# A change to a kernel

A Trainium2 kernel in Tile. Each change is traced through the code before it is run; then its result is given, and at the end why.

## The inputs

From the reference program:

~~~python
D_MODEL = 1024
BATCH = 1
SEQ = 2048
DEPTH = 1
N_META = 16
D_SSM = D_MODEL // 2
D_POOL = D_MODEL - D_SSM
SSM_GROUP = 16
SSM_GROUPS = D_SSM // SSM_GROUP
SSM_STATE = 64
POOL_WINDOWS = (2, 4, 8, 16)
POOL_GROUPS = len(POOL_WINDOWS)
POOL_GROUP_DIM = D_POOL // POOL_GROUPS
D_FF = ((8 * D_MODEL // 3 + 255) // 256) * 256
STEP_MIN = 1e-3
STEP_MAX = 1e-1
EPS = 1e-6
_first_inputs = first_inputs
_narrow_inputs = first_inputs
CHUNK = 64
D_MIX = D_MODEL
D_ATT = D_MIX // 2
N_ATT_HEADS = 8
ATT_HEAD_DIM = D_ATT // N_ATT_HEADS
LEFT_CHUNKS = 8
BAND = (LEFT_CHUNKS + 1) * CHUNK
REL_CLIP = 128
D_GLA_V = D_MIX - D_ATT
N_GLA_HEADS = 4
D_GLA_K = D_GLA_V // 2
GLA_HEAD_K = D_GLA_K // N_GLA_HEADS
GLA_HEAD_V = D_GLA_V // N_GLA_HEADS
GLA_LOW_RANK = 16
GLA_TAU = 16.0
D_PLE = 256
LN_EPS = 1e-5
RMS_EPS = 1e-6
DEEPNORM_ALPHA = (2.0 * DEPTH) ** 0.25
DEEPNORM_BETA = (8.0 * DEPTH) ** -0.25
D_IN_PROJ = 4 * D_ATT + 2 * D_GLA_K + 2 * D_GLA_V + GLA_LOW_RANK
def setup_inputs(seed=0):
    out = dict(first_inputs(seed))
    for name, value in second_inputs(seed + 1).items():
        if name != "x":
            out[name + "_2"] = value
    return out
def setup_inputs(seed=0):
    import zlib
    import numpy as np
    out = dict(_drawn_inputs(seed))
    spreads = {}
    factors = {}
    for name, (base, spread) in spreads.items():
        noise = np.random.default_rng([zlib.crc32(name.encode()), seed]).standard_normal(out[name].shape)
        drawn = base * np.exp(spread * noise) if base else spread * noise
        out[name] = __import__('jax').numpy.asarray(drawn.astype(out[name].dtype))
    for name, factor in factors.items():
        out[name] = (out[name] * factor).astype(out[name].dtype)
    return out
~~~

## The kernel

This version passes the check below. Parts that the changes do not touch are left out, as marked.

~~~python
from contextlib import ExitStack
import concourse.bass as bass
import concourse.tile as tile
from concourse import mybir
F32 = mybir.dt.float32
F32R = mybir.dt.float32r
I32 = mybir.dt.int32
AF = mybir.ActivationFunctionType
ALU = mybir.AluOpType
PSUM = bass.MemoryType.PSUM
D = 1024
KT = 8
S = 2048
NMETA = 16
L = S + NMETA
BLOCKS = ((0, 400), (400, 384), (784, 384), (1168, 384), (1552, 256), (1808, 256))
NBLK = len(BLOCKS)
NB = 400
T = 8
NCH = L // T
NCR = S // T
# ... lines 22 to 24 left out
NFF = 22
EPS = 1e-6
LN_EPS = 1e-5
# ... lines 28 to 30 left out
class Build:
# ... lines 32 to 35 left out
    def tt(self, o, x, y, op, eng=None):
        return (eng or self.dve).tensor_tensor(out=o, in0=x, in1=y, op=op)
    def ts(self, o, x, s1, op0, s2=None, op1=None, eng=None):
        kw = {} if op1 is None else {"op1": op1}
        (eng or self.dve).tensor_scalar(out=o, in0=x, scalar1=s1, scalar2=s2, op0=op0, **kw)
    def stt(self, o, x, s, y, op0, op1):
        return self.dve.scalar_tensor_tensor(out=o, in0=x, scalar=s, in1=y, op0=op0, op1=op1)
    def fn(self, o, x, func, **kw):
        return self.act.activation(out=o, in_=x, func=func, **kw)
    def load(self, o, i):
        self.nc.sync.dma_start(out=o, in_=i)
    def store(self, o, i):
        self.nc.scalar.dma_start(out=o, in_=i)
    def rstd(self, p, ps, n, scale, eps, name, bufs=1, keep=None):
        v = (keep or p).tile([128, n], F32, tag=name, name=name, bufs=bufs)
        self.ts(v, ps, scale, ALU.mult, eps, ALU.add)
        return self.rsqrt(p, v, n)
    def rsqrt(self, p, v, n):
        y = p.tile([128, n], F32, tag="rs_y", name="rs_y")
        self.fn(y, v, AF.Abs_reciprocal_sqrt)
        t = p.tile([128, n], F32, tag="rs_t", name="rs_t")
        self.tt(t, y, y, ALU.mult)
        self.stt(t, t, -0.5, v, ALU.mult, ALU.mult)
        self.stt(v, t, 1.5, y, ALU.add, ALU.mult)
        return v
    def load_raw(self, wp, src, shape, keep=None, eng=None):
        if keep is not None and keep is self.fin:
            raw = keep.tile(shape, F32, tag=f"wr{shape[1]}", name="wr", bufs=1)
        else:
            raw = wp.tile(shape, F32, tag="wr", name="wr", bufs=2)
        self.load(raw, src)
        return raw, wp, shape, keep, eng
    def split_w(self, raw, wp, shape, keep=None, eng=None):
        if shape[1] == 2 and not keep:
            t = self.w2.tile([128, 2, 2, 128], F32R, tag="w2", name="w2")
            hi, lo = t[:, 0], t[:, 1]
            self.fn(hi, raw, AF.Copy)
            self.tt(lo, raw, hi.bitcast(F32), ALU.subtract, eng=eng or self.pool)
# ... lines 74 to 80 stand in the diff
                    ctx.enter_context(self.tc.issue_after(i.ins))
            return self.split_in(raw, keep or wp, shape, bufs, n, eng)
    def split_in(self, raw, p, shape, bufs, n, eng):
        hi = p.tile(shape, F32R, tag="wh" + n, name="wh", bufs=bufs)
        self.fn(hi, raw, AF.Copy)
        lo = p.tile(shape, F32R, tag="wl" + n, name="wl", bufs=bufs)
        self.tt(lo, raw, hi.bitcast(F32), ALU.subtract, eng=eng or self.pool)
# ... lines 88 to 103 stand in the diff
                    for m in range(n - 16 and 16, n):
                        yield a[src][m], sh, None, None
                else:
                    for i in range(4):
                        yield a[src][i // 2, i % 2], [128, 4, n], None, None
        def gate(m, keep=None):
            yield a["w_ple_gate_2"][m], sh, keep, self.dve if m % 2 else None
            yield a["w_ple_2"][m], [128, 2, 128], keep, self.dve
        for b in range(4):
            for m in range(8):
                yield a["w_out_2"][m], sh, None, self.dve if m % 2 else None
                if b == 3 and m >= 3:
                    yield from gate(m, self.fin)
            for m in range(8 if b < 3 else 3):
                yield from gate(m)
    def get_w(self, ahead=1):
        def more():
            d = next(self.w_all, None)
            if d is not None:
                self.w_raw.append(self.load_raw(self.wp, *d))
            return bool(self.w_raw)
        while len(self.w_next) < 1 + ahead and (self.w_raw or more()):
            self.w_next.append(self.split_w(*self.w_raw.pop(0)))
        if not self.w_raw:
            more()
        return self.w_next.pop(0)
    def mm3(self, ps, hi, lo, xh, xl, first=True, last=True):
        n = len(hi)
        for k in range(n):
            self.pe.matmul(ps, lhsT=hi[k], rhs=xh[k], start=(first and k == 0), stop=False)
            self.pe.matmul(ps, lhsT=hi[k], rhs=xl[k], start=False, stop=False)
            self.pe.matmul(ps, lhsT=lo[k], rhs=xh[k], start=False, stop=(last and k == n - 1))
    def tree(self, p, sq, n, eng, tag):
        t4 = p.tile([128, 4, n], F32, tag=tag + "4", name="t4")
        eng.tensor_tensor(out=t4, in0=sq[:, 0:4], in1=sq[:, 4:8], op=ALU.add)
        eng.tensor_tensor(out=t4[:, 0:2], in0=t4[:, 0:2], in1=t4[:, 2:4], op=ALU.add)
        t1 = p.tile([128, n], F32, tag=tag + "1", name="t1")
        eng.tensor_tensor(out=t1, in0=t4[:, 0], in1=t4[:, 1], op=ALU.add)
        return t1
    def run(self):
        tc, a = self.tc, self.a
# ... lines 145 to 151 stand in the diff
                                    ("gg_d", [512, S], F32), ("gv_d", [S, 528], F32), ("mix_d", [D, S], F32)):
                setattr(self, name, dram.tile(shape, dt, name=name))
            const = self.const = ctx.enter_context(tc.tile_pool(name="const", bufs=1))
            self.vec = {}
# ... lines 156 to 164 left out
    def phase_mix(self):
# ... lines 166 to 177 left out
        with ExitStack() as ctx:
            sp = self.sp = ctx.enter_context(tc.tile_pool(name="ssm", bufs=1))
            psx = self.psx = ctx.enter_context(tc.tile_pool(name="psx", bufs=2, space=PSUM))
            xp = ctx.enter_context(tc.tile_pool(name="xa", bufs=1, side="right"))
# ... lines 182 to 234 left out
        t0, n = BLOCKS[b]
# ... lines 236 to 246 left out
        sc = xp.tile([128, 4, 128], F32, tag="vp", name="pw_sc", bufs=3)
# ... lines 248 to 273 left out
        t0, n = BLOCKS[b]
# ... lines 275 to 290 left out
        t0 = BLOCKS[b][0]
# ... lines 292 to 298 left out
        tiles = self.tiles_of(b)
        t0, n = BLOCKS[b]
# ... lines 301 to 304 left out
        ps = psa.tile([128, NB], F32, tag="acc", name="r1_ps")
# ... lines 306 to 312 left out
        hi, lo = w
        t0, n = BLOCKS[b]
        ps = psa.tile([128, NB], F32, tag="acc", name="acc")[:, 0:n]
        ks = range(KT)
# ... lines 317 to 326 left out
        ps = psa.tile([128, 512], F32, tag="acc", name="acc")
# ... lines 328 to 337 left out
        ps = psa.tile([128, 4, 128], F32, tag="acc", name="band_ps")
# ... lines 339 to 343 left out
        pt = xp.tile([128, 4, 128], F32, tag="vp", name="vp", bufs=3)
        self.fn(pt, ps, AF.Copy)
        yield
        ps2 = psa.tile([128, 4, 128], F32, tag="acc", name="pw_ps")
# ... lines 348 to 351 left out
        t0 = (i - 1) * 128
# ... lines 353 to 355 left out
        tt, ts, stt = self.tt, self.ts, self.stt
        def pt(name, shape=None):
            return sp.tile(shape or [128, G], F32, name=name)
        def tmp(name, shape=None, bufs=1):
            return self.st_.tile(shape or [128, G], F32, tag="tmp_" + name, name="tmp_" + name, bufs=bufs)
        pc = {}
# ... lines 362 to 381 left out
        lr, li, step, mag, ang = pt("lr"), pc["lam_im"], pt("step"), pt("mag"), pt("ang")
# ... lines 383 to 398 left out
        r2 = tmp("r2")
# ... lines 400 to 408 left out
            def tl(i):
                t = self.st_.tile([128, full], F32, tag=f"cm{tg}{i}", name=f"cm{i}")[:, 0:n]
                return t if len(shape) == 2 else t.rearrange("p (g w) -> p g w", w=shape[2])
# ... lines 412 to 444 left out
        nr, t1, t2, den = tmp("nr"), tmp("n1"), tmp("n2"), tmp("den")
# ... lines 446 to 471 left out
        for _ in range(3):
# ... lines 473 to 527 left out
    def sl(self, name, shape, bufs=2):
        return self.sp.tile(shape, F32, tag=name, name=name, bufs=bufs)
    def ssm_build(self, bt):
        psx, a, tl = self.psx, self.a, self.sl
        tt, pool, dve = self.tt, self.pool, self.dve
# ... lines 533 to 549 left out
        ps = psx.tile([128, GB, 128], F32, tag="y", name="m1t_ps")
# ... lines 551 to 554 left out
        ps = psx.tile([16, GB, 128], F32, tag="y", name="k_ps")
# ... lines 556 to 586 left out
    def ssm_run(self, bt):
        psx, tt, pool = self.psx, self.tt, self.pool
        def tl(name, shape, bufs=2):
            return self.sr.tile(shape, F32, tag=name, name=name, bufs=bufs)
# ... lines 591 to 596 left out
        for g in range(GB):
# ... lines 598 to 621 left out
            th = tl("th", [128, NCR])
# ... lines 623 to 627 left out
    def split(self, o_hi, o_lo, x, eng=None):
        self.fn(o_hi, x, AF.Copy)
        self.tt(o_lo, x, o_hi.bitcast(F32), ALU.subtract, eng=eng or self.pool)
    def add_sq(self, s, x, first, eng=None):
        if first:
            self.fn(s, x, AF.Square)
            return
        t = self.tmp("sq", 2)
# ... lines 636 to 641 stand in the diff
        lo = self.tp.tile([128, 512], F32R, tag="rr" if self.fp is not None and self.tot_n % 2 else "rs_t", name="sl")
        self.fn(hi, s, AF.Copy)
        self.tt(lo, s, hi.bitcast(F32), ALU.subtract)
        self.pe.matmul(ps, lhsT=self.ones_r, rhs=hi, start=True, stop=False)
        self.pe.matmul(ps, lhsT=self.ones_r, rhs=lo, start=False, stop=True)
        return ps
# ... lines 648 to 653 stand in the diff
            self.tp = ctx.enter_context(tc.tile_pool(name="tmp", bufs=1, side="right"))
            self.wp = ctx.enter_context(tc.tile_pool(name="wring", bufs=2, side="right"))
            self.xr = [x0, ctx.enter_context(tc.tile_pool(name="xring1", bufs=20, side="right"))]
            self.x_n = 0
            self.g2s = self.tp.tile([128, 4], F32, name="g2s")
            self.ts(self.g2s, self.vec["ssm_norm_g"], 0.5, ALU.mult)
# ... lines 660 to 679 stand in the diff
            self.ps_v = ctx.enter_context(tc.tile_pool(name="psv", bufs=2, space=PSUM))
            with tc.tile_pool(name="att", bufs=1) as self.ap_, tc.tile_pool(name="gla", bufs=1) as self.gp, \
                    tc.tile_pool(name="pss", bufs=1, space=PSUM) as self.ps_s, \
                    tc.tile_pool(name="pst", bufs=2, space=PSUM) as self.ps_t:
# ... lines 684 to 691 left out
                xs = self.proj_in(1)
# ... lines 693 to 696 left out
                self.stage, self.rate = 3, 2.4
                self.drain(0)
                self.drain(1)
                self.out_block(1, self.out_block(0, self.out_in(0, 0), 1))
                self.drain(2)
                xin = self.out_block(2, self.out_in(2, 0), 3)
# ... lines 703 to 708 stand in the diff
    def xtile(self, at=None):
# ... lines 710 to 890 stand in the diff
    def pump(self, n=1.0):
        self.credit = min(self.credit + n * self.rate, 3.0)
        while self.credit >= 1 and self.fill and self.fill[0][0] <= self.stage:
            self.credit -= 1
# ... lines 895 to 918 left out
        hi, lo = w
# ... lines 920 to 924 left out
    def load_x(self, src, cols, n=KT, k0=0, at=None):
        xs = []
        for k in range(k0, n):
            raw = self.tmp("raw", 4)
            self.load(raw, src[k * 128:(k + 1) * 128, cols])
            x = self.xtile(at)
            self.fn(x[0], raw, AF.Copy)
            self.tt(x[1], raw, x[0].bitcast(F32), ALU.subtract)
            xs.append(x)
        return xs
    def proj_in(self, half):
        return [self.load_x(self.h2_d, slice(half * 1024 + i * 512, half * 1024 + i * 512 + 512)) for i in range(2)]
    def evac(self):
# ... lines 938 to 944 stand in the diff
        t0 = half * 1024
        def tokens(src, n, done):
            for cb in range(2):
                ws = [self.get_w(), self.get_w(0)]
                for t in range(8):
# ... lines 950 to 952 left out
                    for k in range(KT):
                        whi, wlo = ws[k // 4]
                        xh, xl = x[k][0][:, c], x[k][1][:, c]
                        self.pe.matmul(pt, lhsT=xh, rhs=whi[:, k % 4], start=(k == 0), stop=False)
                        self.pe.matmul(pt, lhsT=xh, rhs=wlo[:, k % 4], start=False, stop=False)
# ... lines 958 to 963 stand in the diff
            for e in range(2):
                self.fn(o[:, :, e, e], pv[:, :, e], AF.Copy)
            for e in range(2):
                self.tt(o[:, :, e, 1 - e], pv[:, :, e], o[:, :, e, e].bitcast(F32), ALU.subtract)
            self.store(self.vh_d[t:t + 128, cb * 512:(cb + 1) * 512], o.rearrange("p j e x d -> p (j e x d)").bitcast(F32))
# ... lines 969 to 977 left out
        for dst, tiles, scale in ((("q", 4, -0.125), ("k", 4, 1.0)),
# ... lines 979 to 981 left out
            for m in range(tiles):
                w = self.get_w()
                for i in range(2):
                    pt = self.ps_p.tile([128, 512], F32, tag="p", name="pt")
                    self.mmp(pt, w, xs[i])
                    r, c = slice(m * 128, m * 128 + 128), slice(t0 + i * 512, t0 + i * 512 + 512)
                    if dst in "qk":
                        hi, lo = (self.evac().bitcast(F32R) for _ in range(2))
                        self.fn(hi, pt, AF.Copy, scale=scale)
# ... lines 991 to 996 stand in the diff
                        self.fn(o, pt, AF.Copy, scale=scale)
# ... lines 998 to 1008 stand in the diff
            self.store(self.eb_d[:, h * 768:(h + 1) * 768], e[:, 0:768])
    def att_setup(self):
        p = self.ap_
        self.PT = [[p.tile([128, 4, 128], F32R, name=f"pt{n}{i}") for i in range(3)] for n in "hl"]
        for pt in self.PT:
# ... lines 1014 to 1022 left out
                bias = p.tile([128, 640], F32, tag="bias", name="bias", bufs=2)
# ... lines 1024 to 1078 left out
        rs = p.tile([128, 1], F32, tag="rsm", name="rsm", bufs=4)
# ... lines 1080 to 1083 left out
    CHUNKS = (((0, 1), (1, 1), (0, 0), None), ((0, 2), (1, 2), (0, 3), (1, 3)), (None, (1, 5), (0, 4), (1, 4)))
    def att_turn(self, cur, ch):
        blocks = cur[6]
        xs = [x for x in range(4) if self.CHUNKS[ch][x] in blocks]
# ... lines 1088 to 1090 left out
        tp = self.ps_t.tile([128, 4, 128], F32, tag="t", name="tp")
# ... lines 1092 to 1094 left out
        hi, lo = self.PT[0][ch], self.PT[1][ch]
# ... lines 1096 to 1100 left out
        pv = self.ps_v.tile([128, 256], F32, tag="v", name="pv")
# ... lines 1102 to 1109 left out
        hi, lo = slice(e * 64, e * 64 + 64), slice(64 - e * 64, 128 - e * 64)
        tmp = self.tmp("sq", 2)[:, 0:256]
# ... lines 1112 to 1152 left out
        nxt = self.gla_gates(*units[0])
# ... lines 1154 to 1169 left out
    def gl_tile(self, name, shape=None, bufs=1):
        return self.gp.tile(shape or [128, 256], F32, tag=name, name=name, bufs=bufs)
    def gla_gates(self, nb, hp):
        tl, tt = self.gl_tile, self.tt
# ... lines 1174 to 1191 left out
        self.fn(az, z, AF.Abs, bias=b)
        self.ts(mn, z, b, ALU.add, 0.0, ALU.min)
        self.fn(az, az, AF.Exp, scale=-1.0)
        self.fn(az, az, AF.Ln, bias=self.ones[:, 0:1])
# ... lines 1196 to 1199 left out
        self.fn(eL, Lc, AF.Exp, scale=1.0 / 16)
        self.fn(en, Lc, AF.Exp, scale=-1.0 / 16)
# ... lines 1202 to 1204 left out
        self.fn(ed, ed, AF.Exp, scale=1.0 / 16)
# ... lines 1206 to 1209 left out
        tl, tt = self.gl_tile, self.tt
# ... lines 1211 to 1218 left out
        tt(kp, k, eL, ALU.mult, eng=self.pool)
        tt(ed, k, ed, ALU.mult, eng=self.pool)
# ... lines 1221 to 1224 left out
        tp = self.ps_t.tile([128, 2, 64], F32, tag="t", name="ktps")
# ... lines 1226 to 1229 left out
        at, kt = self.attm[pr % 2], self.ktp[pr % 2]
# ... lines 1231 to 1241 left out
        at, kt = x
# ... lines 1243 to 1267 left out
        sq = self.tmp("sq", 2)
        self.fn(sq, O.rearrange("p a b -> p (a b)"), AF.Square)
        ps = self.total(sq, self.ps_v, "v", 2)
        rr = self.rstd(self.tp, ps, 512, 1.0 / 128, EPS, "rr")
        gg, gt = self.tmp("raw", 4), self.tmp("raw", 4)
# ... lines 1273 to 1275 left out
        self.fn(gt, gg, AF.Tanh, scale=0.5)
# ... lines 1277 to 1288 left out
    def out_block(self, b, xin, nxt=None):
        a, vec = self.a, self.vec
        c = slice(b * 512, b * 512 + 512)
        x2, pp = self.out_in(b, 1)
        xs = xin + x2
        rr, xin, kept = [], None, []
# ... lines 1295 to 1316 left out
        for m in range(KT):
# ... lines 1318 to 1322 left out
            if m == 5 and nxt is not None:
                self.drain(nxt)
                xin = self.out_in(nxt, 0)
        n = self.out_norm(b, res)
        self.todo = [[n], [n], [n]]
# ... lines 1328 to 1337 left out
        pt = self.ps_p.tile([128, n], F32, tag="p", name="pg")
        self.mmp(pt, w, [(x[0][:, cs], x[1][:, cs]) for x in rr])
        th = self.tmp("t", 2)[:, 0:n]
# ... lines 1341 to 1344 left out
        self.last = ia, self.stt(r, th, 0.5, r, ALU.mult, ALU.add)
    def last_gates(self, c, rr, pp, ws):
        N = 256
        norms = []
        tiles = [self.x1("res", 0).bitcast(F32) for _ in range(KT)]
        for m in range(3):
            self.out_gate(m, self.get_w(), self.get_w(), rr, pp, tiles[m], slice(0, 512))
        for part in range(2):
            cs = slice(part * N, part * N + N)
            res = [t[:, cs] for t in tiles]
            sz = self.fin.tile([128, N], F32, tag="sz", name="sz", bufs=1)
# ... lines 1356 to 1369 left out
        for _ in range(2):
            next(norms[1], None)
    def last_norm(self, cols, h, pm, N, last):
        vec, p = self.vec, self.fin
        mz = p.tile([128, N], F32, tag="mz", name="mz", bufs=1)
        self.ts(mz, pm, 1.0 / D, ALU.mult)
        pv = self.ps_n.tile([128, N], F32, tag="v", name="pv", bufs=2)
        for k in range(KT):
            self.tt(h[k], h[k], mz, ALU.subtract, eng=self.pool if k % 3 == 2 else self.dve)
            sq = p.tile([128, N], F32, tag="sq", name="sq", bufs=3)
# ... lines 1380 to 1384 left out
                    sq0, sv = sq, p.tile([128, N], F32, tag="sv", name="sv", bufs=1)
# ... lines 1386 to 1397 left out
        vec = self.vec
        sz = self.tmp("s", 2)
# ... lines 1400 to 1402 left out
        ps = self.total(sz, self.ps_v, "v", 2)
        mz, sv = self.tmp("s", 2), self.tmp("s", 2)
# ... lines 1405 to 1409 left out
        ps = self.total(sv, self.ps_v, "v", 2)
# ... lines 1411 to 1416 left out
def layouts(i):
# ... lines 1418 to 1425 left out
    def w(m):
        K,N=m.shape
# ... lines 1428 to 1473 left out
~~~

## The check

Each version is built for the chip and then run in the instruction-level simulator with its race detector on. The run must end, and the outputs must be finite and agree with the reference within bounds. A version can fail by a data race, a semaphore race, a deadlock, NaN or inf, wrong values, a read of memory that it has not written, or a refusal by the build. The simulator fills memory that was never written with NaN and refuses most reads of bytes that still belong to an earlier tile. Tile gives a tile its slot at its first write; tiles of one tag take their slots in the order in which the code first writes them, while other ready work may be reordered; a deadlock over slots is found when the kernel is built. The race detector takes semaphore waits and drains, with what follows from them, as order. Queue order serves between TensorE's matmuls and transposes, except in the row-tile case below; on another engine it does not order a compute instruction's write after an earlier compute instruction's read, whatever the distance. It also counts as data races, when nothing orders them, two engines on one PSUM bank and 32-partition quadrant, reads included; two matmuls from different row tiles of one tiling mode into one bank and quadrant; and two Pool instructions in which different Q7 cores both read or both write the same 16 partitions, the cores being counted from each operand's start partition. A wait on an engine's compute instruction covers its earlier compute instructions. Most reads of SBUF or PSUM bytes last written under another tensor's name are refused, padding included.

## Change 1, to the kernel above

~~~diff
--- before.py
+++ after.py
@@ -74,7 +74,7 @@
             return hi, lo
         bufs, n = wp.bufs, ""
         if keep:
-            bufs, n = (2, "") if keep is self.fp else (5, str(shape[1]))
+            bufs, n = 5, str(shape[1])
         with ExitStack() as ctx:
             if keep is not None and keep is self.fin:
                 for i in self.last:
@@ -88,16 +88,18 @@
         return hi, lo
     def load_w(self, *d, **k):
         return self.split_w(*self.load_raw(*d, **k))
-    def weights(self):
+    def weights(self, stage):
         a, sh = self.a, [128, KT, 128]
-        for _ in range(4):
-            for m in range(8):
-                yield a["w_out"][m], sh, None, self.dve
+        if stage == "out":
+            for _ in range(3):
+                for m in range(8):
+                    yield a["w_out"][m], sh, None, None if m % 2 else self.dve
+            return
         for _ in range(2):
             for j in range(NFF):
-                yield a["w_gate"][j], sh, None, None
-                yield a["w_up"][j], sh, None, None
-                yield a["w_down"][j], sh, self.fp, None
+                yield a["w_down"][j], sh, None, None
+        if stage == "down0":
+            return
         for _ in range(2):
             for src, n in (("w_av", 256), ("w_in_2", 16), ("w_gv", 264), ("w_in_2", 20)):
                 if src == "w_in_2":
@@ -145,7 +147,8 @@
         with ExitStack() as ctx:
             dram = ctx.enter_context(tc.tile_pool(name="dram", bufs=1, space=bass.MemoryType.DRAM))
             for name, shape, dt in (("u_d", [4, T, 128, NCH], F32), ("yp_d", [512, S], F32), ("ys_d", [4, T, 128, NCR], F32),
-                                    ("h1_d", [D, S], F32), ("h2_d", [D, S], F32), ("r2_d", [2, 512], F32),
+                                    ("h1_d", [D, S], F32), ("h2_d", [D, S], F32), ("r2_d", [4, 512], F32),
+                                    ("h3_d", [D, S], F32), ("hh_d", [4, NFF, 128, 512], F32), ("hl_d", [4, NFF, 128, 512], F32),
                                     ("eb_d", [128, 8 * 768], F32), ("qh_d", [512, S], F32), ("ql_d", [512, S], F32),
                                     ("kh_d", [512, S], F32), ("kl_d", [512, S], F32), ("vh_d", [S, 1024], F32),
                                     ("ag_d", [512, S], F32), ("gq_d", [256, S], F32), ("gk_d", [256, S], F32),
@@ -636,6 +639,8 @@
         self.fn(t, x, AF.Square)
         self.tt(s, s, t, ALU.add, eng=eng or self.pool)
     def total(self, s, psp=None, tag="st", bufs=1):
+        if psp is None and self.ffn:
+            tag, bufs = "ps", 8
         ps = (psp or self.ps).tile([128, 512], F32, tag=tag, name="st", bufs=bufs)
         hi = self.tp.tile([128, 512], F32R, tag="sq", name="sq", bufs=2)
         self.tot_n += 1
@@ -648,6 +653,7 @@
     def phase_main(self):
         tc = self.tc
         self.tot_n, self.credit, self.rate, self.fill, self.todo, self.ev_n = 0, 0.0, 0.0, [], [], 0
+        self.bg, self.ffn = [], False
         self.fp = self.fin = None
         with ExitStack() as ctx:
             x0 = ctx.enter_context(tc.tile_pool(name="xring0", bufs=16, side="right"))
@@ -660,20 +666,45 @@
             self.hb = self.tp.tile([128, KT], F32, name="hb")
             self.ts(self.hb, self.vec["b_ple_gate_2"], 0.5, ALU.mult)
             self.r2, self.acc = {}, {}
-            self.w_all, self.w_raw, self.w_next = self.weights(), [], []
+            self.w_all, self.w_raw, self.w_next = self.weights("out"), [], []
             with tc.tile_pool(name="ffn", bufs=1) as self.fp:
-                with tc.tile_pool(name="psf", bufs=2, space=PSUM) as self.ps:
+                self.xr.append(self.fp)
+                with tc.tile_pool(name="psf", bufs=8, space=PSUM) as self.ps:
+                    self.ffn = True
                     self.w_next.append(self.get_w(0))
-                    self.xin = self.mix_in(2)
-                    for b, nxt in ((2, 3), (3, 0), (0, 1), (1, None)):
-                        self.mix_out(b, nxt)
-                    self.ffn_half(0)
-                    self.bias_table()
-                    self.ffn_half(1)
+                    self.xm = {b: [None] * KT for b in range(4)}
+                    for part in (1, 0):
+                        ins = [self.mix_in(b, part) for b in (0, 1)]
+                        self.bg = ins
+                        self.run_bg()
+                        if part:
+                            start = self.mix_start()
+                    self.bg = [self.mix_in(b, part) for b in (2, 3) for part in (1, 0)]
+                    self.mix_out((0, 1), start)
+                    self.run_bg()
+                    self.bg = [self.gu_in(0)]
+                    self.mix_out((2,), steps=1)
+                    self.mix_out((3,), steps=1, last=True)
+                    self.run_bg()
+                    for half in range(2):
+                        self.bg = [self.norm(0), self.norm(1)] if half else []
+                        self.gu_half(half)
+                        self.run_bg()
+                        if half == 0:
+                            self.bias_table()
+                            self.bg = [self.gu_in(1)]
+                        else:
+                            self.bg = [self.proj_in_steps()]
+                        self.down(half)
+                        self.run_bg()
+                    self.ffn = False
                 with tc.tile_pool(name="psp0", bufs=4, space=PSUM) as self.ps_p, \
                         tc.tile_pool(name="pst0", bufs=2, space=PSUM) as self.ps:
+                    self.bg = [self.norm(2), self.norm(3)]
                     xs = self.xs1
                     self.proj_half(0, 0, xs)
+                    self.run_bg()
+                self.xr.pop()
             self.fp = None
             self.w2 = ctx.enter_context(tc.tile_pool(name="w2", bufs=1))
             self.ps_p = ctx.enter_context(tc.tile_pool(name="psp", bufs=2, space=PSUM))
@@ -703,6 +734,11 @@
             with tc.tile_pool(name="fin", bufs=1) as self.fin, tc.tile_pool(name="psn", bufs=2, space=PSUM) as self.ps_n:
                 self.out_block(3, xin)
     def x1(self, name, at=None):
+        if self.ffn and at is None:
+            n = self.x_n % 56
+            p, bufs = (self.xr[0], 16) if n < 16 else (self.xr[1], 20) if n < 36 else (self.xr[2], 20)
+            self.x_n += 1
+            return p.tile([128, 512], F32R, tag="x", name=name, bufs=bufs)
         p = self.xr[self.x_n % 36 >= 16 if at is None else at]
         self.x_n += 1
         return p.tile([128, 512], F32R, tag="x", name=name)
@@ -710,181 +746,297 @@
         return self.x1("xh", at), self.x1("xl", at)
     def tmp(self, tag, bufs=1, name=None):
         return self.tp.tile([128, 512], F32, tag=tag, name=name or tag, bufs=bufs)
-    def mix_in(self, b):
+    def bg_step(self, n=1):
+        while n and self.bg:
+            if next(self.bg[0], None) is None:
+                self.bg.pop(0)
+            else:
+                n -= 1
+    def run_bg(self):
+        while self.bg:
+            self.bg_step()
+    def halves(self, x, f, eng=None):
+        self.fn(x[0], f, AF.Copy)
+        self.tt(x[1], f, x[0].bitcast(F32), ALU.subtract, eng=eng)
+    def mix_in(self, b, part):
         t0 = b * 512
-        xs, rs = [None] * 8, {}
-        for part in (1, 0):
-            s = self.tmp("s", 2)
-            for k in range(4):
-                raw = self.tmp("raw", 4)
-                kk = k + 4 * part
-                xs[kk] = x = self.xtile()
-                if part:
-                    self.load(raw, self.yp_d[k * 128:(k + 1) * 128, t0:t0 + 512])
-                    hi, lo, rv = x[0], x[1], raw
-                    g = self.vec["pool_norm_g"][:, k:k + 1]
-                else:
-                    self.load(raw.rearrange("p (t c) -> p t c", t=T),
-                              self.ys_d[k, :, :, t0 // T:t0 // T + 64].rearrange("t p c -> p t c"))
-                    hi, lo = (t.rearrange("p (c t) -> p c t", t=T) for t in x)
-                    rv = raw.rearrange("p (t c) -> p c t", t=T)
-                    g = self.g2s[:, k:k + 1]
-                self.fn(hi, rv, AF.Copy, scale=g)
-                self.stt(lo, rv, g, hi.bitcast(F32), ALU.mult, ALU.subtract)
-                self.add_sq(s, raw, k == 0)
-            rs[part] = s
-        return xs, rs
-    def mix_stat(self, rs, i):
-        for part in (1, 0):
-            s = rs[part]
-            if not part:
-                sn = self.tmp("sq", 2)
-                self.dve.tensor_copy(out=sn.rearrange("p (c t) -> p t c", t=T), in_=s.rearrange("p (t c) -> p t c", t=T))
-                s = sn
-            ps = self.total(s)
-            rs[part] = self.fp.tile([128, 512], F32, tag="hl", name="rs", bufs=5)
-            self.ts(rs[part], ps, 1.0 / (512.0 if part else 2048.0), ALU.mult, EPS, ALU.add)
-        for part in (1, 0):
-            self.rsqrt(self.tp, rs[part], 512)
-    def mix_out(self, b, nxt):
+        xs, raws, s = [], [], self.tmp("s", 2)
+        for k in range(4):
+            x = self.xtile()
+            raw = self.fp.tile([128, 512], F32, tag=("hh", "hl")[k % 2], name="yr", bufs=3)
+            if part:
+                self.load(raw, self.yp_d[k * 128:(k + 1) * 128, t0:t0 + 512])
+            else:
+                self.load(raw.rearrange("p (t c) -> p t c", t=T),
+                          self.ys_d[k, :, :, t0 // T:t0 // T + 64].rearrange("t p c -> p t c"))
+            self.add_sq(s, raw, k == 0)
+            xs.append(x)
+            raws.append(raw)
+        yield 1
+        r = self.tmp("t", 2)
+        ps = self.total(s)
+        by_c = lambda t: t.rearrange("p (c t) -> p c t", t=T)
+        sc = 1.0 / (512.0 if part else 2048.0)
+        if part:
+            self.ts(r, ps, sc, ALU.mult, EPS, ALU.add)
+        else:
+            self.ts(r.rearrange("p (c t) -> p t c", t=T), ps.rearrange("p (t c) -> p t c", t=T), sc, ALU.mult, EPS, ALU.add)
+        self.rsqrt(self.tp, r, 512)
+        for k in range(4):
+            f = raws[k] if part else self.tmp("raw", 4)
+            if part:
+                self.stt(f, f, self.vec["pool_norm_g"][:, k:k + 1], r, ALU.mult, ALU.mult)
+            else:
+                self.stt(by_c(f), raws[k].rearrange("p (t c) -> p c t", t=T), self.g2s[:, k:k + 1], by_c(r),
+                         ALU.mult, ALU.mult)
+            self.halves(xs[k], f)
+            self.xm[b][k + 4 * part] = xs[k]
+        yield 1
+    def mix_mm(self, ps, w, b, part):
+        ks = range(4 * part, 4 * part + 4)
+        x = self.xm[b]
+        self.mm3(ps, [w[0][:, k] for k in ks], [w[1][:, k] for k in ks], [x[k][0] for k in ks], [x[k][1] for k in ks],
+                 first=part == 1, last=part == 0)
+    def mix_ps(self):
+        return self.ps.tile([128, 512], F32, tag="ps", name="mo", bufs=8)
+    def mix_start(self):
+        out = []
+        for m in range(2):
+            w = self.get_w(0 if m else 1)
+            pss = [self.mix_ps() for _ in range(2)]
+            for i in range(2):
+                self.mix_mm(pss[i], w, i, 1)
+            out.append((w, pss))
+        return out
+    def mix_out(self, bs, start=(), steps=8, last=False):
         a = self.a
-        half, i = b // 2, b % 2
-        t0 = b * 512
-        x, rs = self.xin
-        if half == 0:
-            self.acc[i] = self.fp.tile([128, KT, 512], F32, tag="hacc", name="hacc", bufs=2)
-        ss = self.fp.tile([128, 512], F32, tag="s2", name="s2", bufs=1)
+        ss = [self.fp.tile([128, 512], F32, tag="nh", name="ss", bufs=2) for _ in bs]
         for m in range(8):
-            hi, lo = self.get_w()
-            ps = [None, None]
-            for part in (1, 0):
-                ps[part] = self.ps.tile([128, 512], F32, tag="d" if m % 3 == 2 else "gu"[part], name="mo",
-                                        bufs=3 if m % 3 == 2 else 2)
-                ks = range(4 * part, 4 * part + 4)
-                self.mm3(ps[part], [hi[:, k] for k in ks], [lo[:, k] for k in ks], [x[k][0] for k in ks], [x[k][1] for k in ks])
-            if m == 0 and b == 2:
-                self.mix_stat(rs, i)
-            if nxt is not None and m == 1:
-                self.xin = self.mix_in(nxt)
-            if nxt is not None and m == 6:
-                self.mix_stat(self.xin[1], i)
-            xr = self.tmp("raw", 4)
-            self.load(xr, a["x"][m * 128:(m + 1) * 128, NMETA + t0:NMETA + t0 + 512])
-            h = self.acc[i][:, m] if half == 0 else self.tmp("t", 2)
-            t = self.fp.tile([128, 512], F32, tag="hh", name="t", bufs=5)
-            self.tt(t, ps[1], rs[1], ALU.mult)
-            self.tt(h, ps[0], rs[0], ALU.mult)
-            self.tt(xr, xr, t, ALU.add, eng=self.pool)
-            self.tt(h, h, xr, ALU.add)
-            if half:
-                self.store(self.h1_d[m * 128:(m + 1) * 128, t0:t0 + 512], h)
-            self.add_sq(ss, h, m == 0)
-        r = self.r2[i] = self.rstd(self.tp, self.total(ss), 512, 1.0 / D, EPS, "rb", 2, self.fp)
-        if half:
-            self.store(self.r2_d[i:i + 1], r[0:1])
-    def ffn_in(self, half):
-        xs = [[], []]
+            w, pss = start[m] if m < len(start) else (self.get_w(), [self.mix_ps() for _ in bs])
+            for i, b in enumerate(bs):
+                for part in (1, 0)[m < len(start):]:
+                    self.mix_mm(pss[i], w, b, part)
+                c = slice(b * 512, b * 512 + 512)
+                xr, h = self.tmp("raw", 4), self.tmp("t", 2)
+                self.load(xr, a["x"][m * 128:(m + 1) * 128, NMETA + c.start:NMETA + c.stop])
+                self.tt(h, pss[i], xr, ALU.add)
+                self.store(self.h1_d[m * 128:(m + 1) * 128, c], h)
+                self.add_sq(ss[i], h, m == 0)
+            if (m or not start) and m < steps:
+                self.bg_step()
+        if last:
+            self.gu_prime()
+        for i, b in enumerate(bs):
+            r = self.rstd(self.tp, self.total(ss[i]), 512, 1.0 / D, EPS, "rr")
+            self.store(self.r2_d[b:b + 1], r[0:1])
+    def gu_in(self, half):
+        r = []
         for i in range(2):
-            t0 = half * 1024 + i * 512
+            t = self.fp.tile([128, 512], F32, tag="ls", name="r2", bufs=3)
+            self.load(t, self.r2_d[2 * half + i:2 * half + i + 1].to_broadcast([128, 512]))
+            r.append(t)
+        self.xg = {p: [] for p in (1, 2, 6, 5, 7, 3, 4)}
+        g = self.vec["norm2_g"]
+        for k in range(4):
+            x = {p: self.xtile() for p in self.xg}
+            four = []
+            for kk, i in ((k, 0), (k, 1), (k + 4, 0), (k + 4, 1)):
+                t0 = half * 1024 + i * 512
+                f = self.tmp("raw", 4)
+                self.load(f, self.h1_d[kk * 128:(kk + 1) * 128, t0:t0 + 512])
+                self.stt(f, f, g[:, kk:kk + 1], r[i], ALU.mult, ALU.mult)
+                four.append(f)
+            b11, b12, b21, b22 = four
+            t1 = self.tmp("t", 2)
+            self.tt(t1, b12, b11, ALU.subtract)
+            self.halves(x[1], b11)
+            self.halves(x[2], b21)
+            self.tt(b11, b22, t1, ALU.subtract)
+            self.halves(x[6], b11, self.pool)
+            self.halves(x[5], t1)
+            self.tt(b12, b22, b12, ALU.subtract)
+            self.halves(x[7], b12)
+            self.halves(x[3], b22, self.pool)
+            self.tt(b21, b21, b11, ALU.subtract)
+            self.halves(x[4], b21)
+            for p in x:
+                self.xg[p].append(x[p])
+            yield 1
+    def gu_raw(self, j):
+        g = self.wp.tile([128, KT, 128], F32, tag="wr", name="wr", bufs=2)
+        u = self.fp.tile([128, KT, 128], F32, tag="wru", name="wru", bufs=2)
+        self.load(g, self.a["w_gate"][j])
+        self.load(u, self.a["w_up"][j])
+        return g, u
+    def gu_w(self, j):
+        rg, ru = self.gu_raws.pop(0)
+        if j + 1 < NFF:
+            self.gu_raws.append(self.gu_raw(j + 1))
+        w = self.gw = {}
+        lo4, hi4 = slice(0, 4), slice(4, 8)
+        def put(p, q, h, l_):
+            w[p] = (h[:, lo4], l_[:, lo4])
+            if q:
+                w[q] = (h[:, hi4], l_[:, hi4])
+        put(1, 2, *self.split_in(rg, self.wp, [128, KT, 128], 2, "", None))
+        self.tt(ru[:, lo4], rg[:, lo4], ru[:, lo4], ALU.subtract, eng=self.pool)
+        yield 1
+        s2 = self.tmp("sq", 2).rearrange("p (a b) -> p a b", a=4)
+        self.tt(s2, ru[:, hi4], ru[:, lo4], ALU.subtract)
+        th = self.fp.tile([128, 4, 128], F32R, tag="wth", name="wth", bufs=1)
+        tl = self.fp.tile([128, 4, 128], F32R, tag="wtl", name="wtl", bufs=1)
+        self.halves((th, tl), s2)
+        put(6, None, th, tl)
+        self.tt(rg[:, lo4], rg[:, lo4], s2, ALU.add)
+        self.tt(rg[:, hi4], rg[:, hi4], s2, ALU.subtract)
+        yield 1
+        sh = self.fp.tile([128, KT, 128], F32R, tag="wsh", name="wsh", bufs=1)
+        sl = self.fp.tile([128, KT, 128], F32R, tag="wsl", name="wsl", bufs=1)
+        self.halves((sh, sl), rg)
+        put(5, 3, sh, sl)
+        yield 1
+        put(7, 4, *self.split_in(ru, self.wp, [128, KT, 128], 2, "", None))
+        yield 1
+    def gu_prime(self):
+        self.gu_raws = [self.gu_raw(0)]
+        for _ in self.gu_w(0):
+            pass
+    def gu_half(self, half):
+        def product(ps, p, first, last):
+            hi, lo = w[p]
+            x = self.xg[p]
+            ks = range(4)
+            for k in ks:
+                for n, (l_, r_) in enumerate(((hi, 0), (hi, 1), (lo, 0))):
+                    self.pe.matmul(ps, lhsT=l_[:, k], rhs=x[k][r_], start=(first and k == n == 0),
+                                   stop=(k == 3 and n == 2), skip_group_check=True)
+        def bank(name):
+            return self.ps.tile([128, 512], F32, tag="ps", name=name, bufs=8)
+        def gated(g):
+            th = self.tmp("raw", 4)
+            self.fn(th, g, AF.Tanh, scale=0.5)
+            self.stt(th, th, 1.0, g, ALU.add, ALU.mult)
+            return th
+        def put(i, h):
+            hh = self.fp.tile([128, 512], F32R, tag="hh", name="hh", bufs=3)
+            hl = self.fp.tile([128, 512], F32R, tag="hl", name="hl", bufs=3)
+            self.split(hh, hl, h)
+            self.store(self.hh_d[2 * half + i, j], hh.bitcast(F32))
+            self.store(self.hl_d[2 * half + i, j], hl.bitcast(F32))
+        for j in range(NFF):
+            w = self.gw
+            nw = self.gu_w(j + 1) if j + 1 < NFF else iter(())
+            pa, pb = bank("pa"), bank("pb")
+            product(pa, 1, True, False)
+            s1 = self.tmp("t", 2)
+            self.fn(s1, pa, AF.Copy)
+            product(pb, 2, True, True)
+            self.tt(s1, pb, s1, ALU.add)
+            h0 = gated(s1)
+            next(nw, None)
+            product(pa, 6, False, False)
+            s2 = self.tmp("t", 2)
+            self.fn(s2, pa, AF.Copy)
+            pc = bank("pc")
+            product(pc, 5, True, False)
+            p5 = self.tmp("raw", 4)
+            self.fn(p5, pc, AF.Copy)
+            next(nw, None)
+            product(pa, 7, False, False)
+            self.tt(p5, pa, p5, ALU.add)
+            product(pc, 3, False, True)
+            self.tt(s2, pc, s2, ALU.add)
+            h1 = gated(s2)
+            next(nw, None)
+            self.tt(h1, h1, p5, ALU.mult)
+            put(1, h1)
+            self.bg_step()
+            product(pa, 4, False, True)
+            self.tt(h0, pa, h0, ALU.mult)
+            put(0, h0)
+            next(nw, None)
+            self.bg_step()
+            if j == NFF - 1:
+                self.w_all = self.weights(f"down{half}")
+                self.w_next.append(self.get_w(0))
+    def down(self, half):
+        for i in range(2):
+            b = 2 * half + i
+            c = slice(b * 512, b * 512 + 512)
+            pss = []
+            for j in range(NFF):
+                hh = self.fp.tile([128, 512], F32R, tag="hh", name="hh", bufs=3)
+                hl = self.fp.tile([128, 512], F32R, tag="hl", name="hl", bufs=3)
+                self.load(hh.bitcast(F32), self.hh_d[b, j])
+                self.load(hl.bitcast(F32), self.hl_d[b, j])
+                hi, lo = self.get_w()
+                for m in range(KT):
+                    if j == 0:
+                        pss.append(self.ps.tile([128, 512], F32, tag="ps", name="dn", bufs=8))
+                    self.mm3(pss[m], [hi[:, m]], [lo[:, m]], [hh], [hl], first=j == 0, last=j == NFF - 1)
+                if i or j > 1:
+                    self.bg_step()
+            if i and half == 0:
+                self.gu_prime()
+            for m in range(KT):
+                h = self.tmp("raw", 4)
+                self.load(h, self.h1_d[m * 128:(m + 1) * 128, c])
+                self.stt(h, pss[m], 0.5, h, ALU.mult, ALU.add)
+                self.store(self.h3_d[m * 128:(m + 1) * 128, c], h)
+    def proj_in_steps(self):
+        self.ffn, self.x_n, self.xs1 = False, 20, []
+        self.ffn = True
+        for i in range(2):
+            xs = []
             for k in range(KT):
-                if half == 0:
-                    src = self.acc[i][:, k]
-                else:
-                    src = self.tmp("raw", 4)
-                    self.load(src, self.h1_d[k * 128:(k + 1) * 128, t0:t0 + 512])
-                x = self.xtile()
-                g = self.vec["norm2_g"][:, k:k + 1]
-                self.fn(x[0], src, AF.Copy, scale=g)
-                self.stt(x[1], src, g, x[0].bitcast(F32), ALU.mult, ALU.subtract)
-                xs[i].append(x)
-        return xs
-    def ffn_half(self, half):
-        a = self.a
-        xs = self.ffn_in(half) if half == 0 else self.xs1
-        ks = range(KT)
-        hid, wd = {}, {}
-        GF = 2
-        def down(j0):
-            for i in range(2):
-                for m in range(KT):
-                    pt = self.ps.tile([128, 512], F32, tag="d", name="dn", bufs=3)
-                    js = range(j0, j0 + GF)
-                    self.mm3(pt, [wd[j][0][:, m] for j in js], [wd[j][1][:, m] for j in js],
-                             [hid[j, i][0] for j in js], [hid[j, i][1] for j in js])
-                    d = self.acc[i][:, m]
-                    self.stt(d, pt, 0.5, d, ALU.mult, ALU.add)
-        for j in range(NFF):
-            wg, wu = self.get_w(), self.get_w()
-            for i in range(2):
-                x = xs[i]
-                r2 = self.r2[i]
-                pg = self.ps.tile([128, 512], F32, tag="g", name="pg")
-                self.mm3(pg, [wg[0][:, k] for k in ks], [wg[1][:, k] for k in ks], [x[k][0] for k in ks], [x[k][1] for k in ks])
-                self.step()
-                pu = self.ps.tile([128, 512], F32, tag="u", name="pu")
-                self.mm3(pu, [wu[0][:, k] for k in ks], [wu[1][:, k] for k in ks], [x[k][0] for k in ks], [x[k][1] for k in ks])
-                gt = self.tmp("t", 2)
-                self.tt(gt, pg, r2, ALU.mult)
-                th = self.tmp("raw", 4)
-                self.fn(th, gt, AF.Tanh, scale=0.5)
-                self.stt(th, th, 1.0, gt, ALU.add, ALU.mult)
-                self.tt(th, th, r2, ALU.mult, eng=self.pool)
-                self.tt(th, th, pu, ALU.mult)
-                hh = self.fp.tile([128, 512], F32R, tag="hh", name="hh", bufs=5)
-                hl = self.fp.tile([128, 512], F32R, tag="hl", name="hl", bufs=5)
-                self.split(hh, hl, th)
-                hid[j, i] = (hh, hl)
-                self.step()
-            if j % GF == 0 and j:
-                if half == 1 and j == GF:
-                    self.load_acc()
-                down(j - GF)
-            wd[j] = self.get_w()
-            if j == NFF - 1:
-                if half == 0:
-                    for i in range(2):
-                        r = self.r2[i] = self.fp.tile([128, 512], F32, tag="rb", name="rb", bufs=2)
-                        self.load(r, self.r2_d[i:i + 1].to_broadcast([128, 512]))
-                self.xs1 = self.proj_in(0) if half else self.ffn_in(1)
-        down(NFF - GF)
-        n = [self.block_norm(2 * half + i, self.acc[i]) for i in range(2)]
-        for g in n:
-            next(g)
-        self.todo = [n[:1], n[1:], n[:1], n[1:]]
-    def load_acc(self):
-        for i in range(2):
-            t = self.acc[i] = self.fp.tile([128, KT, 512], F32, tag="hacc", name="hacc", bufs=2)
-            self.load(t, self.h1_d.rearrange("(k p) t -> p k t", p=128)[:, :, 1024 + i * 512:1536 + i * 512])
-    def block_norm(self, b, h):
+                n = 20 + i * 16 + 2 * k
+                xs += self.load_x(self.h2_d, slice(i * 512, i * 512 + 512), k + 1, k, int(n % 36 >= 16))
+                yield 1
+            self.xs1.append(xs)
+    def norm(self, b):
         vec = self.vec
-        def tl():
-            return self.fp.tile([128, 512], F32, tag="ls", name="ls", bufs=4)
-        sq, sz = tl(), tl()
+        gf = vec["final_norm_g"]
+        c = slice(b * 512, b * 512 + 512)
+        def tile(k):
+            t = self.fp.tile([128, 512], F32, tag="nh", name="nh", bufs=2)
+            self.load(t, self.h3_d[k * 128:(k + 1) * 128, c])
+            return t
+        sq, sz = self.tmp("s", 2), self.tmp("s", 2)
         for k in range(KT):
-            self.add_sq(sq, h[:, k], k == 0)
-            self.fn(h[:, k], h[:, k], AF.Copy, scale=vec["final_norm_g"][:, k:k + 1])
+            h = tile(k)
+            self.add_sq(sq, h, k == 0)
             if k:
-                self.tt(sz, h[:, 0] if k == 1 else sz, h[:, k], ALU.add)
-        yield
-        mz = self.total(sz)
-        mt = self.fp.tile([128, 512], F32, tag="s2", name="s2", bufs=1)
-        self.ts(mt, mz, 1.0 / D, ALU.mult)
-        r = self.rstd(self.tp, self.total(sq), 512, 1.0 / D, EPS, "ls", 4, self.fp)
-        sv = tl()
+                self.stt(sz, h, gf[:, k:k + 1], sz, ALU.mult, ALU.add)
+            else:
+                self.ts(sz, h, gf[:, 0:1], ALU.mult)
+            if k % 2:
+                yield 1
+        mt = self.fp.tile([128, 512], F32, tag="ls", name="mt", bufs=3)
+        self.ts(mt, self.total(sz), 1.0 / D, ALU.mult)
+        r = self.rstd(self.tp, self.total(sq), 512, 1.0 / D, EPS, "ls", 3, self.fp)
+        yield 1
+        sv = self.tmp("s", 2)
         for k in range(KT):
-            self.tt(h[:, k], h[:, k], mt, ALU.subtract)
-            self.add_sq(sv, h[:, k], k == 0)
-        yield
+            z = tile(k)
+            self.stt(z, z, gf[:, k:k + 1], mt, ALU.mult, ALU.subtract)
+            self.add_sq(sv, z, k == 0)
+            if k % 2:
+                yield 1
         pv = self.total(sv)
-        self.tt(sv, r, r, ALU.mult)
-        self.tt(sv, sv, pv, ALU.mult)
-        s = self.rstd(self.tp, sv, 512, 1.0 / D, LN_EPS, "s2", 1, self.fp)
+        sr = self.tmp("s", 2)
+        self.tt(sr, r, r, ALU.mult)
+        self.tt(sr, sr, pv, ALU.mult)
+        s = self.rstd(self.tp, sr, 512, 1.0 / D, LN_EPS, "ls", 3, self.fp)
         self.tt(s, s, r, ALU.mult)
+        yield 1
         for k in range(KT):
-            o = h[:, k]
-            self.stt(o, o, vec["ln_in_g_2"][:, k:k + 1], s, ALU.mult, ALU.mult)
-            self.fn(o, o, AF.Identity, bias=vec["ln_in_b_2"][:, k:k + 1])
-            self.store(self.h2_d[k * 128:(k + 1) * 128, b * 512:(b + 1) * 512], o)
+            z = tile(k)
+            self.stt(z, z, gf[:, k:k + 1], mt, ALU.mult, ALU.subtract)
+            self.stt(z, z, vec["ln_in_g_2"][:, k:k + 1], s, ALU.mult, ALU.mult)
+            self.fn(z, z, AF.Identity, bias=vec["ln_in_b_2"][:, k:k + 1])
+            self.store(self.h2_d[k * 128:(k + 1) * 128, c], z)
+            if k % 2:
+                yield 1
     def step(self):
         for g in self.todo.pop(0) if self.todo else ():
             next(g, None)
@@ -938,7 +1090,7 @@
         self.ev_n += 1
         if self.fp is not None:
             tag = "hh" if self.ev_n % 2 else "hl"
-            return self.fp.tile([128, 512], F32, tag=tag, name=tag, bufs=5)
+            return self.fp.tile([128, 512], F32, tag=tag, name=tag, bufs=3)
         return self.tmp("s", 2) if self.ev_n % 4 < 2 else self.tmp("t", 2)
     def proj_half(self, half, part, xs):
         a = self.a
@@ -958,6 +1110,8 @@
                         self.pe.matmul(pt, lhsT=xl, rhs=whi[:, k % 4], start=False, stop=(k == KT - 1))
                     self.pump(0.5)
                     done(cb, t0 + t * 128, pt)
+                    if half == part == 0:
+                        self.bg_step()
         def put_v(cb, t, pt):
             o = self.evac().bitcast(F32R).rearrange("p (j e x d) -> p j e x d", j=2, e=2, x=2)
             pv = pt.rearrange("p (j e d) -> p j e d", j=2, e=2)
@@ -991,6 +1145,8 @@
                         self.stt(lo, pt, scale, hi.bitcast(F32), ALU.mult, ALU.subtract)
                         self.store(getattr(self, dst + "h_d")[r, c], hi.bitcast(F32))
                         self.store(getattr(self, dst + "l_d")[r, c], lo.bitcast(F32))
+                        if half == part == 0:
+                            self.bg_step()
                         continue
                     o = self.evac()
                     if i:
@@ -998,11 +1154,9 @@
                     else:
                         self.ts(o, pt, scale, ALU.mult)
                     self.store(getattr(self, dst)[r, c], o)
-                if half == part == 0:
-                    self.step()
     def bias_table(self):
         for h in range(8):
-            e = self.fp.tile([128, 1024], F32, tag="wh", name="e", bufs=2)
+            e = self.fp.tile([128, KT, 128], F32, tag="wru", name="e", bufs=2).rearrange("p a b -> p (a b)")
             self.load(e[:, 511:768], self.a["rel_rev"][:, h])
             self.ts(e[:, 511:768], e[:, 511:768], -1.0, ALU.mult)
             self.dve.tensor_copy(out=e[:, 0:511], in_=e[:, 511:512].to_broadcast([128, 511]))
~~~

### Trace

1. Hunks, in order.
 - `split_w`: the `keep is self.fp` case goes; `5, str(shape[1])` remains for kept weights.
 - `weights(stage)`: "out" yields 24 tiles, then `w_down` twice per half, then the old tail; `w_gate`/`w_up` move to `gu_raw`.
 - DRAM: `r2_d` grows to 4 rows; new `h3_d`, `hh_d`, `hl_d`.
 - `total`: tag "ps", 8 banks, while `self.ffn`.
 - `phase_main`: one PSUM pool of 8 banks; a `bg` list of generators; `fp` joins `xr`.
 - `x1`: a ring of 56 over pools of 16, 20 and 20.
 - Mix, gate/up, down and norm are rewritten; gate/up becomes a seven-product scheme.
 - `evac`: bufs 5 to 3; `proj_half` calls `bg_step`; `bias_table` uses "wru".

2. Is the seven-product algebra right? Let A11, A12 be the gate's low and high k halves, A21, A22 the up's. `four` gives b11=(k,0), b12=(k,1), b21=(k+4,0), b22=(k+4,1).
 Weights: ru low = A11-A21 = S3; s2 = A22-S3 = S2; rg low = A11+S2 = A21+A22 = S1; rg high = A12-S2 = S4. `put(5, 3, ...)` gives S1 and S4; `put(7, 4, ...)` gives S3 and A22.
 Inputs: t1 = b12-b11; x6 = b22-t1 = T2; x7 = b22-b12; x3 = b22; x4 = b21-T2.
 Outputs: pa=P1, s1=P1+P2, the gate of block 0. pa+=P6, copied to s2. pc=P5, copied to p5. pa+=P7, so p5 = P1+P6+P7+P5, the up of block 1. pc+=P3, so s2 = P1+P6+P5+P3, the gate of block 1. pa+=P4 with the sign in x4 gives the up of block 0. All four are Winograd's. `put(1, h1)` and `put(0, h0)` match. Closed.

3. Does reopening `pa` accumulate? Product 1 has `start=True`, products 6, 7 and 4 have `start=False`, each over the full 128x512 bank. The Trainium skill's PSUM page says a matmul without the first flag adds where the bit is set, that the last flag has no effect, and that a synchronised mid-group read is allowed. `product(pa, 6, ...)` follows the ACT copy of `pa` in code, so Tile orders the WAR. `pb`, `pc` have their own banks, and norm's `total` at most one more at a time. Eight suffice. `skip_group_check=True` covers the reopened group.

4. Weight slots across j. "wh"/"wl" have 2 slots: (1,2) and (7,4). The first `next(nw, None)` comes after products 1 and 2 and replaces (1,2); the second after 6 and 5 replaces wth/wtl, read only by 6; the third after 7 and 3 replaces wsh/wsl, read by 5 and 3; the fourth after 4 replaces (7,4). Each overwrite follows its last reader. The new dict `self.gw` is bound only inside the generator's first step, while `w` keeps the old one. Raw: j+2 is loaded when j+1 begins splitting, and raw j was finished an iteration before. At j=21 `iter(())` gives None. Closed.

5. The x ring. `mix_in` for blocks 0,1 takes 0..31. Block 2 takes 32..47, block 3 part 1 takes 48..55, and block 3 part 0 wraps onto 0..7, block 0's part 1. Is that a slot deadlock? `mix_out((0, 1))` makes 7 bg steps, m=1..7; each generator has two, so only the first step of the last runs there, with loads and `add_sq`. Its `halves` run in `run_bg`, after all matmuls of blocks 0 and 1.
 gu_in(0) k=0, at block 2's m=0, takes positions 8..21, blocks 0/1 only. k=1, at block 3's m=0, takes 22..35, including 32..35 of block 2, which is then finished. k=2,3 take 36..55 and 0..7, after block 3. First writes follow dict order 1,2,6,5,7,3,4, as does tile order. gu_in(1) runs in `down(0)`, after gu_half(0). Closed.

6. Positions for `proj_in_steps`: n=20..34 gives `at=1`, 16 tiles; n=36..50 gives `at=0`, 16 tiles. x_n ends at 52, 16 mod 36. The old count was 64+64=128, which is 20 mod 36, then 160, also 16. Later `xtile` calls see the same ring position. `self.xr.pop()` removes `fp` before it closes.

7. `get_w`. Priming leaves w0 in `w_next` and raw1. mix_start takes w0 (splitting w1) and w1 with ahead 0, so both slots are held until m=0,1 of `mix_out`; m=2 then splits w2 and w3, after both are read in code. 24 tiles serve 8+8+8. At the end `w_next` and `w_raw` are empty, so gu_prime's "wr"/"wh" have room. `down0` yields 44, used by 2x22 calls; the second `gu_prime` comes after those. `down1` runs on into the tail one ahead.

8. PSUM in mix and down. mix_start holds 4 banks and the part-0 `total` needs one more. `down` takes all eight at j=0; its bg generators, gu_in and proj_in_steps, use no PSUM. i=1's banks follow i=0's evacuation in code. In proj_half(0, 0) 4+1 banks, with tag "st" as ffn is False.

9. Mix values. Part 0: sums are in (t c) order, r is written through "p (c t) -> p t c", so r is in token order; `by_c(f)` writes token order from the permuted raw. Scales 1/512 and 1/2048 with `g2s` are kept. Start in part 1, stop in part 0, with pss kept per m. Every DVE op has at most one PSUM input. Pool ops have SBUF operands only.

10. DRAM producers. gu_in(0) reads h1_d and r2_d rows 0,1 after `mix_out((0, 1))` stored them; gu_in(1) reads rows 2,3 after both later calls. norm(0), norm(1) read h3_d after `down(0)`, and write h2_d before `down(1)` reads it; norm(2), norm(3) run after `down(1)` and before `proj_in(1)`. `hh_d[b, j]` is wholly stored before `down`. Tile tracks these as tensors.

11. Could small rings deadlock? mix_in holds 2 "hh" and 2 "hl" of 3. "raw" has four in gu_in, all dead by the step's end; gu_half has three. "s": sq, sz, then sv, sr after both totals read the first two. "ls": mt, r, s are exactly 3, and the next norm starts after the last reader; gu_in's r2 pair ends earlier. "nh" holds two `ss` in `mix_out((0, 1))` with no norm active. "sq": s2 dies within its step. "wru" in bias_table follows u_21's last use, and all of columns 0..767 are written. No cycle.

12. Space in `fp`, KiB per partition. Old: hh and hl 20, hacc 32, s2 2, wh and wl 16, ls 8, rb 4 = 82, i.e. 83968 bytes. New: x 40, hh and hl 12, nh 4, ls 6, wru 8, wth and wtl 4, wsh and wsl 8 = 82, i.e. 83968 bytes. Equal; the other pools' printed tags do not grow.

13. Weighing: no fault was found. The riskiest access is block 3's wrap onto x positions 0..7, closed by the 7 steps of `if (m or not start) and m < steps`. Next is the reopened `pa`, closed by `start=(first and k == n == 0)` with `first` False. The residue is the unseen lines and the rounding of the seven products, which hi/lo splits keep near fp32. The forecast is a pass.

Verdict before the run: it passes the check (chance of passing: 86 in 100).

### Result

The version passed the check. It also gave the right result on a Trainium2 chip.

## Why change 1 passed

A near version deadlocked:

~~~text
DeadlockException: Deadlock detected!
Tile yr_4228 (needed by I-4229, InstDMACopy from kernel.py::46) is waiting for a slot of tag 'hh' of pool 'ffn' (bufs=3); all of that tag's slots are held by yr_4189, yr_4201, yr_4216.
Tile yr_4235 (needed by I-4236, InstDMACopy from kernel.py::46) is waiting for a slot of tag 'hl' of pool 'ffn' (bufs=3); all of that tag's slots are held by yr_4194, yr_4208, yr_4221.
Tile wru_6132 (needed by I-6134, InstDMACopy from kernel.py::46) is waiting for a slot of tag 'wru' (without tag= or offset=, a tile's tag is its name) of pool 'ffn' (bufs=2); all of that tag's slots are held by wru_5965, wru_5969.
[cut]
~~~

From that version to this one:

~~~diff
--- before.py
+++ after.py
@@ -676,7 +676,4 @@
                     for part in (1, 0):
                         ins = [self.mix_in(b, part) for b in (0, 1)]
-                        for n in range(3) if part else ():
-                            for g in ins:
-                                next(g, None)
                         self.bg = ins
                         self.run_bg()
@@ -795,6 +792,4 @@
             self.halves(xs[k], f)
             self.xm[b][k + 4 * part] = xs[k]
-            if k == 1:
-                yield 1
         yield 1
     def mix_mm(self, ps, w, b, part):
~~~

The place most likely to break is the raw-tile ring in `mix_in`. One generator's first step loads four `yr` tiles, two on "hh" and two on "hl", with `bufs=3` each. They are released only by the second step, after `self.total(s)`.

The kernel sets `self.bg = ins` and calls `run_bg`. `bg_step` advances only `self.bg[0]`, so block 0's second step stands in the code before block 1's loads.

The near version advanced both generators in turn for part 1, so block 1's loads preceded block 0's second step. The message fits: "hh" is held by yr_4189, yr_4201 (block 0) and yr_4216 (block 1) while yr_4228 waits; "hl" likewise, with yr_4235 waiting.

The link that closes the cycle is likely tag "sq". Block 1's later `add_sq` tiles precede block 0's `hi` in `total` on that tag and need the waiting loads; block 0's `yr` tiles are freed only after that `hi`. The printed message does not name "sq". The wru_6132 line is likely downstream.

The rule is the check's own: tiles of one tag are first written in code order. Removing the `k == 1` yield alone was not run.

The trace in hindsight. Step 11 comes nearest: "mix_in holds 2 "hh" and 2 "hl" of 3" is the right count. It does not say that two open generators would want 4 of 3, nor that `self.bg[0]` keeps them apart. It also covers "sq" only by `s2`, not by the tag that `add_sq` and `total` share. Step 13 ranks the x-ring wrap and the reopened `pa` as riskiest; the near version broke at neither. The pass settles for the simulator, and the right chip result for the chip, the doubt in step 13 about left-out lines and the rounding of the seven products.

To carry over. When generators that share a small tile ring are run one after another or interleaved, count the tiles held by all open generators at once. Then check whether the step that frees them needs another tag whose earlier tiles in code order wait on that ring.
